# A change to a kernel

A Trainium2 kernel in Tile. Each change is traced through the code before it is run; then its result is given, and at the end why.

## The inputs

From the reference program:

~~~python
D_MODEL = 1024
BATCH = 1
SEQ = 1024
DEPTH = 1
CHUNK = 64
GLA_HEADS = 4
GLA_DK = 64
GLA_DV = 128
GLA_GATE_RANK = 16
GLA_TAU = 16.0
ATT_HEADS = 8
ATT_DH = 64
IDX_HEADS = 8
IDX_DH = 32
TOPK_MAX = 256
Q_BLOCK = CHUNK
REL_BUCKETS = 32
REL_MAX_DIST = 128
N_GROUPS = 4
EXPERTS_PER_GROUP = 8
N_EXPERTS = N_GROUPS * EXPERTS_PER_GROUP
EXPERT_TOPK = 2
D_EXPERT = 128
EPS = 1e-6
GLA_QK_W = GLA_HEADS * GLA_DK
GLA_V_W = GLA_HEADS * GLA_DV
ATT_W = ATT_HEADS * ATT_DH
IDX_Q_W = IDX_HEADS * IDX_DH
SPLITS = (GLA_QK_W, GLA_QK_W, GLA_V_W, GLA_V_W, GLA_GATE_RANK, ATT_W, ATT_W, ATT_W, IDX_Q_W, IDX_DH, IDX_HEADS, D_MODEL, D_MODEL)
D_IN = 2 * GLA_QK_W + 2 * GLA_V_W + GLA_GATE_RANK + 3 * ATT_W + IDX_Q_W + IDX_DH + IDX_HEADS + 2 * D_MODEL
kernel_name = 'hybrid_gla_dsa_hmoe_block'
_drawn_inputs = setup_inputs
def setup_inputs(seed: int = 0) -> dict:
    key = jax.random.key(seed)
    ks = jax.random.split(key, 20)
    f32 = jnp.float32
    def nrm(k, shape, scale):
        return jax.random.normal(k, shape, f32) * scale
    def gain(k, shape):
        return 1.0 + 0.02 * jax.random.normal(k, shape, f32)
    L = DEPTH
    return {
        'x': nrm(ks[0], (BATCH, SEQ, D_MODEL), 1.0),
        'g_mix': gain(ks[1], (L, D_MODEL)),
        'w_in': nrm(ks[2], (L, D_MODEL, D_IN), D_MODEL ** -0.5),
        'w_alpha2': nrm(ks[3], (L, GLA_GATE_RANK, GLA_QK_W), GLA_GATE_RANK ** -0.5),
        'b_alpha': nrm(ks[4], (L, GLA_QK_W), 0.1),
        'g_gla': gain(ks[5], (L, GLA_DV)),
        'w_br_gla': nrm(ks[6], (L, GLA_V_W, D_MODEL), GLA_V_W ** -0.5),
        'g_q': gain(ks[7], (L, ATT_DH)),
        'g_k': gain(ks[8], (L, ATT_DH)),
        'rel_bias': nrm(ks[9], (REL_BUCKETS, ATT_HEADS), 0.3),
        'w_br_att': nrm(ks[10], (L, ATT_W, D_MODEL), ATT_W ** -0.5),
        'w_out': nrm(ks[11], (L, D_MODEL, D_MODEL), D_MODEL ** -0.5),
        'g_ffn': gain(ks[12], (L, D_MODEL)),
        'w_rg': nrm(ks[13], (L, D_MODEL, N_GROUPS), D_MODEL ** -0.5),
        'b_rg': nrm(ks[14], (L, N_GROUPS), 0.01),
        'w_re': nrm(ks[15], (L, D_MODEL, N_EXPERTS), D_MODEL ** -0.5),
        'b_re': nrm(ks[16], (L, N_EXPERTS), 0.01),
        'w_gate': nrm(ks[17], (L, N_EXPERTS, D_MODEL, D_EXPERT), D_MODEL ** -0.5),
        'w_up': nrm(ks[18], (L, N_EXPERTS, D_MODEL, D_EXPERT), D_MODEL ** -0.5),
        'w_down': nrm(ks[19], (L, N_EXPERTS, D_EXPERT, D_MODEL), D_EXPERT ** -0.5),
    }
def setup_inputs(seed=0):
    import zlib
    import numpy as np
    out = dict(_drawn_inputs(seed))
    spreads = {}
    factors = {'g_gla': 2.875, 'g_q': 8.0, 'g_k': 8.0, 'b_rg': 10.686, 'b_re': 3.551, 'rel_bias': 3.717}
    for name, (base, spread) in spreads.items():
        noise = np.random.default_rng([zlib.crc32(name.encode()), seed]).standard_normal(out[name].shape)
        drawn = base * np.exp(spread * noise) if base else spread * noise
        out[name] = jnp.asarray(drawn.astype(out[name].dtype))
    for name, factor in factors.items():
        out[name] = (out[name] * factor).astype(out[name].dtype)
    return out
~~~

## The kernel

This version passes the check below. Parts that the changes do not touch are left out, as marked.

~~~python
import math
from contextlib import ExitStack
import numpy as np
import concourse.bass as bass
import concourse.tile as tile
from concourse import mybir
from concourse.bass import ds
from concourse._compat import with_exitstack
F32 = mybir.dt.float32
F32R = mybir.dt.float32r
BF16 = mybir.dt.bfloat16
I32 = mybir.dt.int32
AF = mybir.ActivationFunctionType
ALU = mybir.AluOpType
AX = mybir.AxisListType
PSUM = bass.MemoryType.PSUM
DRAM = bass.MemoryType.DRAM
SCHED = mybir.DependencyInfo(mybir.DependencyClass.NoSync, mybir.DependencyReason.SCHED_ONLY)
SYNC = mybir.DependencyInfo(mybir.DependencyClass.Sync, mybir.DependencyReason.SCHED_ONLY)
P = 128
G_KB, Q1_KB, TOP_KB = 92, 64, 51.5
T = 1024
D = 1024
NT = T // P
KT = D // P
H = 8
EPS = 1e-6
NEG = -1e30
SENT = -3.0e38
R = 96
OOB = 1 << 20
NE = 32
NB = 10
SLOTS = (NB + 1) * R
C_QA, C_KA, C_VA, C_RA, C_ALR = 0, 256, 512, 1024, 1536
C_QB, C_KB, C_VB, C_QI, C_GA, C_GB = 1552, 2064, 2576, 3088, 3384, 4408
def _bucket(rel):
    n = np.abs(rel)
    nf = np.maximum(n, 1).astype(np.float32)
    large = 8 + (np.log(nf / np.float32(8)) / np.float32(math.log(16.0)) * np.float32(8)).astype(np.int32)
    large = np.minimum(large, 15)
    return np.where(rel > 0, 16, 0) + np.where(n < 8, n, large)
_COLS = [("ident", P), ("suf", P), ("lt", P), ("ones", P), ("cmask", P), ("ind2", 2), ("iota_e", NE),
         ("tok", NT), ("tie8", 8), ("tie4", 4), ("thr", NB), ("pid", 1)]
_OFF = {}
# ... lines 46 to 49 left out
C_W = _o
def _constants():
    c = np.zeros((P, C_W), np.float32)
    p = np.arange(P)
    def put(name, v):
        o, w = _OFF[name]
        c[:, o:o + w] = v
# ... lines 57 to 72 left out
    oh[:, 512 + NE * NB:] = np.tile(np.arange(NB) + 1, NE)[None, :]
# ... lines 74 to 79 left out
def block_kernel(ctx, tc, x, g_mix, w_in, w_alpha2, b_alpha, g_gla, w_br_gla, g_q, g_k, rel_bias, w_br_att,
# ... lines 81 to 84 left out
    w_in, w_br_gla, w_br_att, w_out = w_in[0], w_br_gla[0], w_br_att[0], w_out[0]
    w_gate, w_up, w_down = w_gate[0], w_up[0], w_down[0]
    sb = ctx.enter_context(tc.tile_pool(name="sb", bufs=1))
    psA = ctx.enter_context(tc.tile_pool(name="psA", bufs=2, space=PSUM))
    psB = ctx.enter_context(tc.tile_pool(name="psB", bufs=3, space=PSUM))
    psC = ctx.enter_context(tc.tile_pool(name="psC", bufs=1, space=PSUM))
    drp = ctx.enter_context(tc.tile_pool(name="drp", bufs=1, space=DRAM))
    G = sb.tile([P, G_KB * 256], F32, name="G")
    q1s = ctx.enter_context(ExitStack())
    Q1 = q1s.enter_context(tc.tile_pool(name="q1", bufs=1, reuse_waits="tile")).tile([P, Q1_KB * 256], F32R, name="Q1")
    def V(kb, n, dt=F32):
        o = int(kb * 256)
        assert o + n <= G_KB * 256
        a = G[:, o:o + n]
        return a if dt is F32 else a.bitcast(dt)
    def Q(kb, n):
        return Q1[:, int(kb * 256):int(kb * 256) + n]
    phase = ctx.enter_context(ExitStack())
    def new_phase(name):
        phase.close()
        return phase.enter_context(tc.tile_pool(name=name, bufs=1, reuse_waits="tile"))
    def dump(name, ap):
        if name in dbg:
            nc.sync.dma_start(dbg[name], ap)
    def bankA(name):
        return psA.tile([P, 2, 512], F32, tag="A", name=name)
    def bankB(name):
        return psB.tile([P, 512], F32, tag="B", name=name)
    def bankC(name):
        return psC.tile([P, 512], F32, tag="C", name=name)
    def f(ap):
        return ap.bitcast(F32)
    cc = V(0, C_W)
    nc.sync.dma_start(cc, cst)
    def C(name):
        o, w = _OFF[name]
        return cc[:, o:o + w]
    ident = C("ident")
    co = [C_W]
    def small(n, dt=F32):
        o = co[0]
        co[0] += n
        assert co[0] <= 12 * 256, co[0]
        a = G[:, o:o + n]
        return a if dt is F32 else a.bitcast(dt)
    sm_i = {}
    def ring(name, n, bufs):
        if name not in sm_i:
            sm_i[name] = [[small(n) for _ in range(bufs)], 0]
        r = sm_i[name]
        r[1] += 1
        return r[0][(r[1] - 1) % bufs]
# ... lines 137 to 140 left out
    MAGIC = 0x5F3759DF
    def rsqrt(dst, ss, n, w):
        v, t, r = (ring(f"{k}_{w}", w, 2) for k in ("nv", "nt", "nr"))
        nc.vector.tensor_scalar(v, ss, 1.0 / n, EPS, op0=ALU.mult, op1=ALU.add)
        nc.vector.tensor_scalar(r.bitcast(I32), v.bitcast(I32), 1, None, op0=ALU.logical_shift_right)
        nc.vector.tensor_scalar(r.bitcast(I32), r.bitcast(I32), -1.0, float(MAGIC), op0=ALU.mult, op1=ALU.add)
        for k in range(3):
            nc.vector.tensor_mul(t, r, r)
            nc.vector.scalar_tensor_tensor(t, t, -0.5, v, op0=ALU.mult, op1=ALU.mult)
            nc.vector.scalar_tensor_tensor(dst if k == 2 else r, t, 1.5, r, op0=ALU.add, op1=ALU.mult)
    nc.scalar.preload_act_table_set("natural_log_exp_and_others")
    def rstd_of(dst, ss, n):
        nc.scalar.activation(dst, ss, AF.Ln, scale=1.0 / n, bias=epsc)
        nc.scalar.activation(dst, dst, AF.Exp, scale=-0.5)
    Q2t = new_phase("top1").tile([P, 32 * 256], F32R, name="Q2")
    side = ctx.enter_context(ExitStack())
    def new_side(name):
        side.close()
        return side.enter_context(tc.tile_pool(name=name, bufs=1, side="right", reuse_waits="tile"))
    def Q2(kb, n):
        return Q2t[:, int(kb * 256):int(kb * 256) + n]
    hnh = Q(0, 8192).rearrange("p (k t) -> p k t", k=KT)
    hnl = Q(32, 8192).rearrange("p (k t) -> p k t", k=KT)
    gmix = V(81, 1024)
    nc.sync.dma_start(gmix, g_mix.to_broadcast([P, D]))
    def wchunk(raw, hi, lo, kt, n, parts, eng=None):
        r3, hi, lo = (t.rearrange("p (k c) -> p k c", k=kt) for t in (raw, hi, lo))
        c0 = 0
        for src, w in parts:
            nc.sync.dma_start(r3[:, :, c0:c0 + w], src.rearrange("(k p) c -> p k c", p=P))
            c0 += w
        nc.scalar.activation(hi, r3, AF.Copy)
        (eng or nc.vector).tensor_sub(lo, r3, f(hi))
        return hi, lo
    def mm3(o, kt, lh, ll, rh, rl):
        seq = []
        for k in range(kt):
            seq += [(lh(k), rh(k)), (lh(k), rl(k)), (ll(k), rh(k))]
        for i, (a, b) in enumerate(seq):
            nc.tensor.matmul(o, a, b, start=(i == 0), stop=(i == len(seq) - 1))
    def tcproj(o, i, wh, wl, c0, n):
        s = slice(i * P, (i + 1) * P)
        mm3(o, KT, lambda k: hnh[:, k, s], lambda k: hnl[:, k, s],
            lambda k: wh[:, k, c0:c0 + n], lambda k: wl[:, k, c0:c0 + n])
    wslot = [0]
    def next_w(kt, n, parts):
        b = 16 * (wslot[0] % 2)
        wslot[0] += 1
        eng = nc.gpsimd if wslot[0] > 8 else None
        return wchunk(V(29, kt * n), Q2(b, kt * n), Q2(b + 8, kt * n), kt, n, parts, eng)
    IW = 312
    s1 = new_side("side1")
    KL = 5
    rawi, wih = (t.rearrange("p (k c) -> p k c", k=KT) for t in (V(29, KT * IW), Q2(0, KT * IW)))
    wils = [t.rearrange("p (k c) -> p k c", c=IW) for t in (Q2(9.75, KL * IW), s1.tile([P, (KT - KL) * IW], F32R, name="wil")[:, :])]
# ... lines 196 to 213 left out
    kist = s1.tile([P, 1024], F32R, name="kist")[:, :]
    qst = [s1.tile([P, 1024], F32R, name=f"qs{j}") for j in range(2)]
# ... lines 216 to 220 left out
        ts_ = slice(i * P, (i + 1) * P)
# ... lines 222 to 226 left out
        rs = ring("rs", 1, 2)
        rstd_of(rs, ss, D)
        nc.vector.scalar_tensor_tensor(xs, xt, rs, gmix, op0=ALU.mult, op1=ALU.mult)
        pt = bankA(f"xT{i}")
# ... lines 231 to 235 left out
        pp = bankB(f"pidx{i}")
# ... lines 237 to 256 left out
        la = V(89, 256)
        nc.scalar.activation(la, pz[:, :256], AF.Abs)
        nc.scalar.activation(la, la, AF.Exp, scale=-1.0)
        nc.scalar.activation(la, la, AF.Ln, bias=onec)
# ... lines 261 to 275 left out
    for i in range(2, NT):
        W = (i + 1) * P
# ... lines 278 to 285 left out
        nc.vector.tensor_sub(qs[64:], pq[64:], f(qs[64:]))
        npc = 1 if W <= 512 else 2
        wp = W // npc
        scv = sc[i].rearrange("p (a w) -> p a w", a=npc)
        for h in range(H):
            pS = bankA(f"pS{i}_{h}")
            for a in range(npc):
                nc.tensor.matmul(pS[:, a, :wp], qs[:, h, :], kist[:, a * wp:(a + 1) * wp], start=True, stop=True)
            rl = V(81 + 4 * (nrl % 2), W).rearrange("p (a w) -> p a w", a=npc)
            nrl += 1
            nc.scalar.activation(rl, pS[:, :npc, :wp], AF.Relu)
            if h == 0:
                nc.vector.tensor_scalar(scv, rl, wisc[:, i, 0:1], None, op0=ALU.mult)
            else:
                nc.vector.scalar_tensor_tensor(scv, rl, wisc[:, i, h:h + 1], scv, op0=ALU.mult, op1=ALU.add)
        nc.gpsimd.memset(sc[i][:64, W - 64:], NEG)
        dump(f"sc{i}", sc[i])
    if stop == "idx":
        return
    wh, wl = next_w(KT, 256, [(w_in[:, C_KA:C_KA + 256], 256)])
    for i in range(NT):
        pp = bankB(f"pk{i}")
        tcproj(pp[:, :256], i, wh, wl, 0, 256)
        nc.vector.tensor_mul(Et[:, i, :], pp[:, :256], Et[:, i, :])
    wh, wl = next_w(KT, 256, [(w_in[:, C_QA:C_QA + 256], 256)])
    for a in range(2):
        for th in range(2):
            pp = bankB(f"pqa{a}{th}")
            cs, t2 = slice(a * P, (a + 1) * P), slice(th * 512, th * 512 + 512)
            mm3(pp, KT, lambda k: wh[:, k, cs], lambda k: wl[:, k, cs], lambda k: hnh[:, k, t2], lambda k: hnl[:, k, t2])
            nc.scalar.activation(qT[:, a, t2], pp, AF.Copy, scale=0.125)
    vo = V(39, 4096).rearrange("p (i c) -> p i c", i=NT)
    for a in range(2):
        wh, wl = next_w(KT, 256, [(w_in[:, C_VA + 256 * a:C_VA + 256 * a + 256], 256)])
        for i in range(NT):
            pp = bankB(f"pv{a}{i}")
            tcproj(pp[:, :256], i, wh, wl, 0, 256)
            nc.scalar.activation(vo[:, i, a * 256:(a + 1) * 256], pp[:, :256], AF.Copy)
    sprev = V(55, 256)
    nc.gpsimd.memset(sprev, 0.0)
    for i in range(NT):
        if i % 4 == 0:
            oss = ring("oss", 16, 2).rearrange("p (i h) -> p i h", i=4)
        po = bankA(f"po{i}")
        pov = po[:, :, :256].rearrange("p b (a d) -> p a b d", a=2)
        for s in range(2):
            c = 2 * i + s
            r64 = slice(64 * s, 64 * s + 64)
            pu = bankC(f"pu{c}")
            for h in range(4):
                a, hh = divmod(h, 2)
                nc.tensor.matmul(pu[64 * hh:64 * hh + 64, a * P:(a + 1) * P], Et[r64, i, h * 64:(h + 1) * 64],
                                 vo[r64, i, h * P:(h + 1) * P], start=True, stop=True)
            sn = V(55 + 1 + (c % 3), 256)
            for a in range(2):
                nc.vector.scalar_tensor_tensor(sn[:, a * P:(a + 1) * P], sprev[:, a * P:(a + 1) * P],
                                               dec[:, a, c:c + 1], pu[:, a * P:(a + 1) * P], op0=ALU.mult, op1=ALU.add)
            sprev = sn
            for h in range(4):
                a, hh = divmod(h, 2)
                d64 = slice(64 * hh, 64 * hh + 64)
                nc.tensor.matmul(po[r64, hh, a * P:(a + 1) * P], qT[d64, a, c * 64:(c + 1) * 64],
                                 sn[d64, a * P:(a + 1) * P], start=True, stop=True)
        jk = V(81 + 2 * (i % 2), 512)
        nc.scalar.activation(jk.rearrange("p (a b d) -> p a b d", a=2, b=2), pov, AF.Square)
        nc.scalar.activation(vo[:, i, :].rearrange("p (a b d) -> p a b d", a=2, b=2), pov, AF.Copy)
        nc.vector.tensor_reduce(oss[:, i % 4, :], jk.rearrange("p (h d) -> p h d", h=4), axis=AX.X, op=ALU.add)
        if i % 4 == 3:
            rs = ring("rs16", 16, 2)
            rsqrt(rs, oss.rearrange("p i h -> p (i h)"), 128, 16)
            v4 = vo[:, i - 3:i + 1, :].rearrange("p i (h d) -> p (i h) d", h=4)
            nc.vector.tensor_mul(v4, v4, rs[:, :, None].to_broadcast([P, 16, P]))
    oTd = drp.tile([512, T], F32, name="oTd")
    nr = 0
    for a in range(2):
        wh, wl = next_w(KT, 256, [(w_in[:, C_RA + 256 * a:C_RA + 256 * a + 256], 256)])
        for i in range(NT):
            pp = bankB(f"pra{a}{i}")
            tcproj(pp[:, :256], i, wh, wl, 0, 256)
            th = V(85 + nr % 2, 256)
            t2 = V(87 + nr % 2, 256)
            nr += 1
            nc.scalar.activation(th, pp[:, :256], AF.Tanh, scale=0.5)
            nc.vector.scalar_tensor_tensor(t2, th, 1.0, pp[:, :256], op0=ALU.add, op1=ALU.mult)
            vv = vo[:, i, a * 256:(a + 1) * 256]
            nc.vector.tensor_mul(vv, vv, t2)
            if a == 1:
                pt = bankC(f"poT{i}").rearrange("p (h t) -> p h t", h=4)
                for h in range(4):
                    nc.tensor.transpose(pt[:, h, :], vo[:, i, h * P:(h + 1) * P], ident)
                ot = V(59 + 2 * (i % 2), 512).rearrange("p (h t) -> p h t", h=4)
                nc.scalar.activation(ot, pt, AF.Copy, scale=ggl)
                nc.sync.dma_start(oTd.rearrange("(h d) t -> d h t", h=4)[:, :, i * P:(i + 1) * P], ot)
    dump("oT", oTd.rearrange("(h d) t -> d h t", h=4))
    if stop == "gla":
        return
    rb = small(8)
    nc.sync.dma_start(rb[:32], rel_bias)
    ohs = V(89, 384)
    nc.sync.dma_start(ohs[:32], onehot[:32, :384])
    pl = bankC("plut")
    nc.tensor.matmul(pl[:8, :384], rb[:32, :8], ohs[:32, :384], start=True, stop=True)
    lut = V(90.5, 384)
    nc.vector.tensor_copy(lut[:8], pl[:8, :384])
    lutd = drp.tile([8, 384], F32, name="lutd")
    nc.sync.dma_start(lutd, lut[:8])
    s2 = new_side("side2")
    Tb = s2.tile([P, 2048], F32, name="Tb").rearrange("p (h s) -> p h s", h=H)
    rb2 = s2.tile([P, 1024], F32, name="rbc")[:, :]
    rbct = [rb2[:, :512], rb2[:, 512:]]
    PT3 = s2.tile([P, 1024], F32, name="PT3")[:, :]
    sm0 = [s2.tile([P, P], F32, name=f"sm0{j}")[:, :] for j in range(6)]
    la = lutd[:, :]
    flip = sm0[0]
    bandt = [rb2, PT3]
    nc.sync.dma_start(flip, onehot[:, 384:512])
    for j in range(2):
        nc.sync.dma_start(bandt[j].rearrange("p (h s) -> p h s", h=4),
                          bass.AP(tensor=la.tensor, offset=la.offset + 4 * 384 * j, ap=[[1, P], [384, 4], [1, 256]]))
    for j in range(4):
        pf = bankB(f"pflip{j}")
        nc.tensor.matmul(pf, flip, bandt[j // 2][:, 512 * (j % 2):512 * (j % 2) + 512], start=True, stop=True)
        nc.scalar.activation(Tb[:, 2 * j:2 * j + 2, :], pf.rearrange("p (h s) -> p h s", h=2), AF.Copy)
    nc.vector.tensor_tensor(Tb[:, :, P:], Tb[:, :, P:], C("cmask")[:, None, :].to_broadcast([P, H, P]), op=ALU.add)
    dump("Tb", Tb)
    gd = [drp.tile([D, T], F32, name=f"gd{g}") for g in range(2)]
    ng = 0
    for g, c0 in ((0, C_GA), (1, C_GB)):
        for c4 in range(4):
            wh, wl = next_w(KT, 256, [(w_in[:, c0 + 256 * c4:c0 + 256 * c4 + 256], 256)])
            for a in range(2):
                pg = bankA(f"pg{g}{c4}{a}")
                cs = slice(a * P, (a + 1) * P)
                for th in range(2):
                    t2 = slice(th * 512, th * 512 + 512)
                    mm3(pg[:, th, :], KT, lambda k: wh[:, k, cs], lambda k: wl[:, k, cs],
                        lambda k: hnh[:, k, t2], lambda k: hnl[:, k, t2])
                tg = V((81, 85, 59)[ng % 3], 1024)
                ng += 1
                nc.scalar.activation(tg, pg.rearrange("p a b -> p (a b)"), AF.Tanh, scale=0.5)
                nc.sync.dma_start(gd[g][(2 * c4 + a) * P:(2 * c4 + a + 1) * P, :], tg)
    kf = V(55, 4096).rearrange("p (i c) -> p i c", i=NT)
    qf = V(71, 4096).rearrange("p (i c) -> p i c", i=NT)
    vf = V(39, 4096).rearrange("p (i c) -> p i c", i=NT)
    kst = Q(0, 8192).rearrange("p (h t) -> p h t", h=H)
    qhh, qlo = ([hnl[:, :, (2 * j + m) * P:(2 * j + m + 1) * P] for j in range(2)] +
                [Q(32 + 8 * j + 4 * m, 1024).rearrange("p (h t) -> p h t", h=H) for j in range(2)] * 3 for m in range(2))
    PTt = [V(29, 1024), V(33, 1024), V(87, 1024), PT3]
    atf = kf.rearrange("p i (a t) -> p i a t", a=4)
    lohi = (slice(0, 64), slice(64, P))
    def prep(i):
        ts_ = slice(i * P, (i + 1) * P)
        for src, g8, isk in ((kf, gk8, True), (qf, gq8, False)):
            pk = bankB(f"p{'k' if isk else 'q'}T{i}").rearrange("p (a t) -> p a t", a=4)
            for a in range(4):
                nc.tensor.transpose(pk[:, a, :], src[:, i, a * P:(a + 1) * P], ident)
            for j, r in enumerate(lohi):
                if isk:
                    hi, hi2, lo = kst[:64, j::2, ts_], None, kst[64:, j::2, ts_]
                else:
                    hi, hi2, lo = qhh[i][:64, j::2, :], qhh[i][64:, j::2, :], qlo[i][:64, j::2, :]
                nc.scalar.activation(hi, pk[r], AF.Copy, scale=g8[r])
                if hi2 is not None:
                    nc.scalar.activation(hi2, pk[r], AF.Copy, scale=g8[r])
                nc.vector.scalar_tensor_tensor(lo, pk[r], g8[:64], f(hi), op0=ALU.mult, op1=ALU.subtract)
    cnt = {"sm": 0, "sm0": 0, "band": 0, "pt": 0}
    def nxt(name, tiles):
        cnt[name] += 1
        return tiles[(cnt[name] - 1) % len(tiles)]
    rs8s, sms, pavs = {}, {}, {}
    def logits(i, h):
        W = (i + 1) * P
        nb = min(W, 256)
        n1 = W - nb
        pieces = {640: [(0, 0, 384), (1, 384, 256)]}.get(W, [(0, 0, min(W, 512))] + ([(1, 512, W - 512)] if W > 512 else []))
        band = Tb[:, h, 256 - nb:]
        if i >= 2:
            band = nxt("band", bands)
            nc.gpsimd.tensor_tensor(band, Tb[:, h, :], sc[i][:, n1:], op=ALU.add)
        pS = bankA(f"pL{i}_{h}")
        for (b, n0, n) in pieces:
            nc.tensor.matmul(pS[:, b, :n], qhh[i][:, h, :], kst[:, h, n0:n0 + n], start=True, stop=False)
            nc.tensor.matmul(pS[:, b, :n], qlo[i][:64, h, :], kst[:64, h, n0:n0 + n], start=False, stop=True)
        sf = pS.rearrange("p a b -> p (a b)")
        sm = nxt("sm", smt) if i else nxt("sm0", sm0)
        sms[i, h] = sm
        nm = ring("nm", 2, 4)
        b0 = 512 if W == 640 else n1
        if n1:
            nc.vector.tensor_tensor_reduce(out=sm[:, :n1], in0=sf[:, :n1], in1=sc[i][:, :n1], scale=-1.0, scalar=bigc,
                                           op0=ALU.add, op1=ALU.min, accum_out=nm[:, 0:1])
        nc.vector.tensor_tensor_reduce(out=sm[:, n1:W], in0=sf[:, b0:b0 + nb], in1=band, scale=-1.0,
                                       scalar=nm[:, 0:1] if n1 else bigc, op0=ALU.add, op1=ALU.min,
                                       accum_out=nm[:, 1:2])
        if i not in rs8s:
            rs8s[i] = ring("rs8", 8, 2)
        nc.scalar.activation(sm[:, :W], sm[:, :W], AF.Exp, scale=-1.0, bias=nm[:, 1:2], accum_out=rs8s[i][:, h:h + 1])
    def ptrans(i, h):
        PT = nxt("pt", PTt).rearrange("p (b t) -> p b t", b=8)
        sm = sms.pop((i, h))
        for b0 in range(0, i + 1, 4):
            n = min(4, i + 1 - b0)
            pt = bankB(f"pPT{i}_{h}_{b0}").rearrange("p (b t) -> p b t", b=4)
            for b in range(n):
                nc.tensor.transpose(pt[:, b, :], sm[:, (b0 + b) * P:(b0 + b + 1) * P], ident)
            if (b0 // 4 + h) % 2:
                nc.scalar.activation(PT[:, b0:b0 + n, :], pt[:, :n, :], AF.Copy)
            else:
                nc.vector.tensor_copy(PT[:, b0:b0 + n, :], pt[:, :n, :])
        return PT
    def values(i, hp, PTs):
        if hp == 0:
            pavs[i] = bankC(f"pav{i}").rearrange("p (a t) -> p a t", a=4)
        for b in range(i + 1):
            for hh in range(2):
                h = 2 * hp + hh
                nc.tensor.matmul(pavs[i][64 * hh:64 * hh + 64, hp, :], vf[:, b, h * 64:(h + 1) * 64], PTs[hh][:, b, :],
                                 start=(b == 0), stop=(b == i))
        if hp < 3:
            return
        at = atf[:, i]
        nc.scalar.activation(at, pavs[i], AF.Copy)
        rec = ring("rec8", 8, 2)
        nc.vector.reciprocal(rec, rs8s[i])
        rbc = rbct[i % 2]
        nc.vector.tensor_copy(rbc.rearrange("p (h d) -> p h d", h=H), rec[:, :, None].to_broadcast([P, H, 64]))
        prb = bankB(f"prb{i}").rearrange("p (a t) -> p a t", a=4)
        for a in range(4):
            nc.tensor.transpose(prb[:, a, :], rbc[:, a * P:(a + 1) * P], ident)
        nc.vector.tensor_mul(at, at, prb)
    pairs = [(i, hp) for i in range(NT) for hp in range(4)]
    steps = 0
    def step():
        nonlocal steps
        i, hp = pairs[steps]
        steps += 1
        PTs = []
        for hh in range(2):
            if steps < len(pairs):
                i2, hp2 = pairs[steps]
                logits(i2, 2 * hp2 + hh)
            PTs.append(ptrans(i, 2 * hp + hh))
        values(i, hp, PTs)
        if hp == 1 and 1 <= i < NT - 1:
            prep(i + 1)
    def start(j):
        if j in (2, 4):
            prep(j // 2 - 1)
        if j == 5:
            logits(0, 0)
            logits(0, 1)
        if j in (6, 7):
            step()
    nj = 0
    for dst, c0, isv in ((kf, C_KB, False), (qf, C_QB, False), (vf, C_VB, True)):
        for a in range(2):
            wh, wl = next_w(KT, 256, [(w_in[:, c0 + 256 * a:c0 + 256 * a + 256], 256)])
            for i in range(NT):
                pp = bankB(f"pqkv{c0}_{a}_{i}")
                tcproj(pp[:, :256], i, wh, wl, 0, 256)
                dd = dst[:, i, a * 256:(a + 1) * 256]
                if isv:
                    nc.scalar.activation(dd, pp[:, :256], AF.Copy)
                    if a == 1:
                        start(i)
                    continue
                if i == 0:
                    qss = ring("qss", 32, 2).rearrange("p (i h) -> p i h", i=NT)
                nc.scalar.activation(dd, pp[:, :256], AF.Copy)
                for h in range(4):
                    jk = V(87 + nj % 4, 64)
                    nj += 1
                    nc.scalar.activation(jk, dd[:, 64 * h:64 * h + 64], AF.Square, accum_out=qss[:, i, h:h + 1])
            if not isv:
                rs = ring("rs32", 32, 2)
                rsqrt(rs, qss.rearrange("p i h -> p (i h)"), 64, 32)
                d4 = dst[:, :, a * 256:(a + 1) * 256].rearrange("p i (h d) -> p i h d", h=4)
                nc.vector.tensor_mul(d4, d4, rs.rearrange("p (i h) -> p i h", i=NT)[:, :, :, None].to_broadcast([P, NT, 4, 64]))
    dump("qf", qf)
    dump("kf", kf)
    dump("vf", vf)
    for i in range(2, NT):
        for r in range(32):
            m8 = ring("m8", 8, 2)
            nc.vector.max(out=m8, in_=sc[i])
            nc.vector.match_replace(out=sc[i], in_to_replace=m8, in_values=sc[i], imm_value=SENT)
        nc.vector.tensor_scalar(sc[i], sc[i], SENT, NEG, op0=ALU.not_equal, op1=ALU.mult)
        dump(f"mk{i}", sc[i])
    if stop == "sel":
        return
    p3 = new_phase("top2")
    smt = [p3.tile([P, 1024], F32, name=f"sm{j}")[:, :] for j in range(6)]
    bands = [p3.tile([P, 256], F32, name=f"band{j}")[:, :] for j in range(8)]
    while steps < len(pairs):
        step()
    for i in range(NT):
        dump(f"at{i}", atf[:, i])
    if stop == "att":
        return
    side.close()
    p4 = new_phase("top3")
    wbt = [p4.tile([P, 2048], F32R, name=f"wb{j}") for j in range(2)]
    atht = p4.tile([P, 4096], F32R, name="ath")
    atlt = p4.tile([P, 4096], F32R, name="atl")
    oTh, oTl, ath, atl = (t.rearrange("p (h t) -> p h t", h=4) for t in (Q(48, 4096), Q(0, 4096), atht, atlt))
    for h in range(4):
        o4 = V(71 + 4 * h, 1024)
        nc.sync.dma_start(o4, oTd[h * P:(h + 1) * P, :])
        nc.scalar.activation(oTh[:, h, :], o4, AF.Copy)
        nc.vector.tensor_sub(oTl[:, h, :], o4, f(oTh[:, h, :]))
    woh, wol = ([Q(o, 4096).rearrange("p (k c) -> p k c", k=KT) for o in oo] for oo in ((16, 0), (32, 48)))
    mxt = [V(76 + 4 * i if i < 4 else 44 + 4 * i, 1024).rearrange("p (k t) -> p k t", k=KT) for i in range(NT)]
    mxhalf = [V(o, 4096).rearrange("p (i k t) -> p i k t", i=4, k=KT) for o in (76, 60)]
    nw = 0
    ngt = 0
    ntm = 0
    for g in range(2):
        bh, bl, wsrc = ((oTh, oTl, w_br_gla), (ath, atl, w_br_att))[g]
        for c4 in range(4):
            wh, wl = wchunk(V(12 + 4 * (nw % 2), 1024), wbt[nw % 2][:, :1024], wbt[nw % 2][:, 1024:], 4, 256, [(wsrc[:, 256 * c4:256 * c4 + 256], 256)])
            nw += 1
            if nw == 1:
                for i in range(NT):
                    ts_ = slice(i * P, (i + 1) * P)
                    nc.scalar.activation(ath[:, :, ts_], atf[:, i], AF.Copy)
                    nc.vector.tensor_sub(atl[:, :, ts_], atf[:, i], f(ath[:, :, ts_]))
            for a in range(2):
                ct = 2 * c4 + a
                cs = slice(a * P, (a + 1) * P)
                tg = V((20, 29, 33)[ngt % 3], 1024)
                ngt += 1
                nc.sync.dma_start(tg, gd[g][ct * P:(ct + 1) * P, :])
                for th in range(2):
                    t2 = slice(th * 512, th * 512 + 512)
                    pp = bankB(f"py{g}{ct}{th}")
                    mm3(pp, 4, lambda k: wh[:, k, cs], lambda k: wl[:, k, cs], lambda k: bh[:, k, t2], lambda k: bl[:, k, t2])
                    m = mxhalf[th][:, :, ct, :]
                    pp4, tg4 = (t.rearrange("p (i t) -> p i t", i=4) for t in (pp[:, :], tg[:, t2]))
                    if g == 0:
                        nc.vector.scalar_tensor_tensor(m, tg4, 1.0, pp4, op0=ALU.add, op1=ALU.mult)
                    else:
                        tm = V(24.5 + 2 * (ntm % 2), 512).rearrange("p (i t) -> p i t", i=4)
                        ntm += 1
                        nc.vector.scalar_tensor_tensor(tm, tg4, 1.0, pp4, op0=ALU.add, op1=ALU.mult)
                        nc.gpsimd.tensor_add(m, m, tm)
            if g == 1:
                hf, cs = c4 // 2, slice(256 * (c4 % 2), 256 * (c4 % 2) + 256)
                raw = V((37, 45)[c4 % 2], 2048).rearrange("p (k c) -> p k c", k=KT)
                nc.sync.dma_start(raw, w_out[:, 256 * c4:256 * c4 + 256].rearrange("(k p) c -> p k c", p=P))
                nc.scalar.activation(woh[hf][:, :, cs], raw, AF.Copy)
                nc.vector.tensor_sub(wol[hf][:, :, cs], raw, f(woh[hf][:, :, cs]))
    phase.close()
    xp = ctx.enter_context(tc.tile_pool(name="xp", bufs=1, side="right", reuse_waits="tile"))
    raws = [(t[:, :2048], t[:, 2048:]) for t in [xp.tile([P, 3072], F32, name="rawx")]]
    p5s = ctx.enter_context(ExitStack())
    p5 = p5s.enter_context(tc.tile_pool(name="top4", bufs=1, side="right", reuse_waits="tile"))
    mh, ml = ([p5.tile([P, 1024], F32R, name=f"{n}{j}").rearrange("p (k t) -> p k t", k=KT) for j in range(2)] for n in ("mh", "ml"))
    x1t = [p5.tile([P, 1024], F32, name=f"x1{j}")[:, :] for j in range(3)]
    h2t = [V(53, 1024), p5.tile([P, 1024], F32, name="h2b")[:, :]]
    hTt = p5.tile([P, 1024], F32, name="hT")
    tab = drp.tile([SLOTS * NE, 2], I32, name="tab")
# ... lines 647 to 655 left out
    nc.sync.dma_start(wr[:, :, 4:36], w_re[0].rearrange("(k p) c -> p k c", p=P))
    nc.sync.dma_start(br[:, 0:4], b_rg.to_broadcast([P, 4]))
    nc.sync.dma_start(br[:, 4:36], b_re.to_broadcast([P, 32]))
    gT = small(KT)
    nc.sync.dma_start(gT, g_ffn.rearrange("a (k p) -> p (a k)", p=P))
    nc.vector.tensor_mul(wr, wr, gT[:, :, None].to_broadcast([P, KT, 36]))
    lg = V(22.05, NT * 36).rearrange("p (i c) -> p i c", i=NT)
    nc.sync.dma_start(gffn, g_ffn.to_broadcast([P, D]))
    h2d = drp.tile([T, D], F32, name="h2d")
    moe = Moe(nc, tc, V, C, bankA, bankB, bankC, drp, h2d, out, lg, tab, onehot, w_gate, w_up, w_down, ident, raws)
    def split_mix(i):
        nc.scalar.activation(mh[i % 2], mxt[i], AF.Copy)
        nc.vector.tensor_sub(ml[i % 2], mxt[i], f(mh[i % 2]))
        nc.sync.dma_start(x1t[i % 3], x[i * P:(i + 1) * P, :])
    pws = {}
    def project(i, hf):
        if hf == 0:
            pws[i] = bankA(f"pw{i}")
        mm3(pws[i][:, hf, :], KT, lambda k: mh[i % 2][:, k, :], lambda k: ml[i % 2][:, k, :],
            lambda k: woh[hf][:, k, :], lambda k: wol[hf][:, k, :])
    def norm_route(i):
        ts_ = slice(i * P, (i + 1) * P)
        x1, h2 = x1t[i % 3], h2t[i % 2]
        hT = hTt.rearrange("p (k t) -> p k t", k=KT)
        plg = bankC(f"plg{i}")
        ss = ring("ss2", 2, 2)
        pw = pws.pop(i)
        for hf in range(2):
            xh = x1[:, 512 * hf:512 * hf + 512]
            if hf:
                nc.vector.scalar_tensor_tensor(xh, pw[:, hf, :], 0.5, xh, op0=ALU.mult, op1=ALU.add)
            pt = bankB(f"ph{i}{hf}").rearrange("p (b t) -> p b t", b=4)
            for k in range(4):
                nc.tensor.transpose(pt[:, k, :], xh[:, k * P:(k + 1) * P], ident)
            nc.scalar.activation(hT[:, 4 * hf:4 * hf + 4, :], pt, AF.Copy)
            for k in range(4 * hf, 4 * hf + 4):
                q = nc.tensor.matmul(plg[:, :36], hT[:, k, :], wr[:, k, :], start=(k == 0), stop=(k == KT - 1))
            nc.scalar.activation(h2[:, 512 * hf:512 * hf + 512], xh, AF.Square, accum_out=ss[:, hf:hf + 1])
        moe.logits_mm = q
        nc.gpsimd.dma_start(out[ts_, :], x1)
        dump(f"x1_{i}", x1)
        rs = ring("rs", 1, 2)
        nc.vector.tensor_add(ss[:, 0:1], ss[:, 0:1], ss[:, 1:2])
        rsqrt(rs, ss[:, 0:1], D, 1)
        nc.vector.scalar_tensor_tensor(lg[:, i, :], plg[:, :36], rs, br, op0=ALU.mult, op1=ALU.add)
        def rows(late=None):
            q = nc.vector.scalar_tensor_tensor(h2, x1, rs, gffn, op0=ALU.mult, op1=ALU.mult)
            if late:
                after(q, late)
            nc.gpsimd.dma_start(h2d[ts_, :], h2)
        return rows
    def after(late, early):
        tc.add_manual_dep(late.ins, early.ins.name, SCHED, reason="order of issue")
    split_mix(0)
    for i in range(NT):
# ... lines 711 to 713 left out
        if i in (3, 6):
            moe.raws.append((V(76, 2048), V(84, 1024)) if i == 3 else (V(60, 2048), V(88, 1024)))
            moe.load(len(moe.raws) - 1)
        if i:
            norm_route(i - 1)()
        xh = x1t[i % 3][:, :512]
        nc.vector.scalar_tensor_tensor(xh, pws[i][:, 0, :], 0.5, xh, op0=ALU.mult, op1=ALU.add)
        project(i, 1)
        if i and i % 2 == 0:
# ... lines 723 to 725 left out
    vp = phase.enter_context(tc.tile_pool(name="vp", bufs=1, reuse_waits="tile"))
# ... lines 727 to 734 left out
    vp2 = p5s.enter_context(tc.tile_pool(name="vp2", bufs=1, side="right", reuse_waits="tile"))
# ... lines 736 to 739 left out
class Moe:
    def __init__(self, nc, tc, V, C, bankA, bankB, bankC, drp, h2d, out, lg, tab, onehot, w_gate, w_up, w_down, ident, raws):
        for k, v in list(locals().items()):
            if k != "self":
# ... lines 744 to 756 left out
    def keep(self, m):
        a = self.V(self.ko / 256, m)
        self.ko += m
        assert self.ko <= 20.75 * 256
        return a
    def load(self, j, wg=None, wu=None, wd=None, late=None):
# ... lines 763 to 769 left out
        if late:
            self.tc.add_manual_dep(q.ins, late.ins.name, SYNC, reason="the tokens' rows come first")
# ... lines 772 to 774 left out
    def route(self, i0, i1, early=None):
        nc, C, V = self.nc, self.C, self.V
# ... lines 777 to 780 left out
        def big(*shape):
            m = int(np.prod(shape))
            a = V(bo[0] / 256, m)
            bo[0] += m
            assert bo[0] <= end
            if len(shape) == 1:
                return a
            names = "abcd"[:len(shape)]
            return a.rearrange(f"p ({' '.join(names)}) -> p {' '.join(names)}",
                               **{names[j]: shape[j] for j in range(len(shape))})
        def bc(ap, shape):
            return ap.to_broadcast(shape)
        lg = self.lg[:, i0:i1, :]
        gl, el = lg[:, :, 0:4], lg[:, :, 4:36].rearrange("p i (g e) -> p i g e", g=4)
        tt = big(n)
        def first_max(dst, src, tie, w, m):
            nc.vector.tensor_reduce(m, src, axis=AX.X, op=ALU.max)
            nc.vector.tensor_tensor(dst, src, bc(m[:, :, None], [P, n, w]), op=ALU.is_equal)
            nc.vector.tensor_mul(dst, dst, bc(tie[:, None, :], [P, n, w]))
            nc.vector.tensor_reduce(tt, dst, axis=AX.X, op=ALU.max)
            nc.vector.tensor_tensor(dst, dst, bc(tt[:, :, None], [P, n, w]), op=ALU.is_equal)
# ... lines 802 to 810 left out
        s1, s2 = big(n, 4, 8), big(n, 4, 8)
# ... lines 812 to 818 left out
        pp = self.bankC(f"prank{i0}")
        for i in range(n):
            s = slice(i * NE, (i + 1) * NE)
            q = nc.tensor.matmul(pp[:, s], C("lt"), cnf[:, i, :], start=True, stop=False)
            if early:
                self.tc.add_manual_dep(q.ins, early.ins.name, SCHED, reason="order of issue")
            nc.tensor.matmul(pp[:, s], C("ones"), self.cum[:, i0 + i, :], start=False, stop=True)
        ex, gs, dd, w12 = big(n, 4), big(n), big(n), big(2, n)
# ... lines 827 to 831 left out
        nc.vector.scalar_tensor_tensor(gs, dd, 1.0, gs, op0=ALU.add, op1=ALU.mult)
# ... lines 833 to 856 left out
    def finish_routing(self, dump):
        nc, C, V, tab = self.nc, self.C, self.V, self.tab
# ... lines 859 to 863 left out
        def big(m):
            o[0] += m
            assert o[0] <= 18.5 * 256
            return V(o[0] / 256 - m / 256, m)
# ... lines 868 to 885 left out
        lstd = self.drp.tile([P, 4], I32, name="lstd")
# ... lines 887 to 890 left out
    def begin(self, vp):
        n0 = len(self.raws)
        self.raws += [(t[:, :2048], t[:, 2048:]) for t in [vp.tile([P, 3072], F32, name=f"raw{j}") for j in range(3)]]
        for j in range(n0, len(self.raws)):
            self.load(j)
        self.XG = [vp.tile([P, 1024], F32, name=f"xg{j}")[:, :] for j in range(4)]
        for t in self.XG:
            self.nc.gpsimd.memset(t, 0.0)
    def run(self, vp, stop):
        nc, tc, V, ident = self.nc, self.tc, self.V, self.ident
        NR, XG = len(self.raws), self.XG
        AC = [V(o, 1024) for o in (68, 72, 53, 12)][:4]
        HD = [V(57 + 1.5 * j, 384) for j in range(2)]
        WG, XT = ([[vp.tile([P, m], F32R, name=f"{nm}{j}{q}")[:, :] for q in "hl"] for j in range(2)]
                  for nm, m in (("wg", 2048), ("xt", KT * R)))
        def split(j, raw, late=False):
            hi, lo = WG[j % 2]
            for n in range(2):
                s = slice(1024 * n, 1024 * n + 1024)
                nc.scalar.activation(hi[:, s], raw[0][:, s], AF.Copy)
                q = nc.vector.tensor_sub(lo[:, s], raw[0][:, s], hi[:, s].bitcast(F32))
                if late:
                    tc.add_manual_dep(q.ins, self.routed.ins.name, SCHED, reason="routing first")
        def mm3(o, pairs):
            seq = [q for (lh, ll), (rh, rl) in pairs for q in ((lh, rh), (lh, rl), (ll, rh))]
            for i, (a, b) in enumerate(seq):
                nc.tensor.matmul(o, a, b, start=(i == 0), stop=(i == len(seq) - 1))
        done = {}
        def gather_x(j, idx):
            return nc.gpsimd.indirect_dma_start(out=XG[j % 4][:R], out_offset=None, in_=self.h2d,
                                         in_offset=bass.IndirectOffsetOnAxis(ap=idx, axis=0),
                                         bounds_check=T - 1, oob_is_err=False)
        def xpose(j):
            pt = self.bankA(f"pxg{j}").rearrange("p a (b t) -> p (a b) t", b=4)
            xg = XG[j % 4]
            for k in range(KT):
                nc.tensor.transpose(pt[:, k, :R], xg[:R, k * P:(k + 1) * P], ident[:R, :R])
            xh, xl = (t.rearrange("p (k t) -> p k t", k=KT) for t in XT[j % 2])
            nc.scalar.activation(xh, pt[:, :, :R], AF.Copy)
            nc.vector.tensor_sub(xl, pt[:, :, :R], xh.bitcast(F32))
        def gate_up(j):
            w = [t.rearrange("p (k c) -> p k c", k=KT) for t in WG[j % 2]]
            x = [t.rearrange("p (k t) -> p k t", k=KT) for t in XT[j % 2]]
            pg = self.bankB(f"pgu{j}")
            mm3(pg[:R, :256], [([t[:, k, :] for t in x], [t[:, k, :] for t in w]) for k in range(KT)])
            th, hd = HD[j % 2][:, 0:P], HD[j % 2][:, P:2 * P]
            nc.scalar.activation(th[:R], pg[:R, :P], AF.Tanh, scale=0.5)
            nc.vector.scalar_tensor_tensor(hd[:R], th[:R], 1.0, pg[:R, :P], op0=ALU.add, op1=ALU.mult)
            nc.vector.tensor_mul(hd[:R], hd[:R], pg[:R, P:256])
        def hid_T(j):
            hd, hT = HD[j % 2][:, P:2 * P], HD[j % 2][:, 2 * P:3 * P]
            ph = self.bankC(f"phd{j}")
            nc.tensor.transpose(ph[:, :R], hd[:R], ident[:R, :R])
            nc.scalar.activation(hT[:, :R], ph[:, :R], AF.Copy)
        def down(j, raw, wgt):
            hT = HD[j % 2][:, 2 * P:3 * P]
            for half in range(2):
                py = self.bankB(f"py{j}{half}")
                s = slice(512 * half, 512 * half + 512)
                nc.tensor.matmul(py[:R], hT[:, :R], raw[1][:, s], start=True, stop=True)
                av = AC[j % 4][:R, s]
                if half:
                    nc.scalar.activation(av, py[:R], AF.Copy, scale=wgt)
                else:
                    nc.vector.tensor_scalar(av, py[:R], wgt, None, op0=ALU.mult)
        def scatter(j, idx):
            return nc.gpsimd.indirect_dma_start(out=self.out, out_offset=bass.IndirectOffsetOnAxis(ap=idx, axis=0),
                                                in_=AC[j % 4][:R], in_offset=None, bounds_check=T - 1, oob_is_err=False,
                                                compute_op=ALU.add)
        def apart(a, g):
            for q in range(4):
                if q != g:
                    for b in done.get(q, []):
                        tc.declare_no_dep(a.ins, b.ins, reason="tokens of another group")
            done.setdefault(g, []).append(a)
# ... lines 966 to 1009 left out
_INS = ['x', 'g_mix', 'w_in', 'w_alpha2', 'b_alpha', 'g_gla', 'w_br_gla', 'g_q', 'g_k', 'rel_bias', 'w_br_att', 'w_out',
        'g_ffn', 'w_rg', 'b_rg', 'w_re', 'b_re', 'w_gate', 'w_up', 'w_down']
_OUTS = [((1, 1024, 1024), 'float32')]
def kernel(**inputs):
# ... lines 1014 to 1021 left out
    for name, a in feeds:
        arrays[f"in_{name}_dram"] = a
        args.append(nc.dram_tensor(f"in_{name}_dram", a.shape, _mybir.dt.from_np(a.dtype), kind="ExternalInput").ap())
    for i, (shape, dtype) in enumerate(_OUTS):
        dt = _mybir.dt.from_np(np.dtype(dtype))
        args.append(nc.dram_tensor(f"out_{i}_dram", shape, dt, kind="ExternalOutput").ap())
# ... lines 1028 to 1033 left out
~~~

## The check

Each version is built for the chip and then run in the instruction-level simulator with its race detector on. The run must end, and the outputs must be finite and agree with the reference within bounds. A version can fail by a data race, a semaphore race, a deadlock, NaN or inf, wrong values, a read of memory that it has not written, or a refusal by the build. The simulator fills memory that was never written with NaN and refuses most reads of bytes that still belong to an earlier tile. Tile gives a tile its slot at its first write; tiles of one tag take their slots in the order in which the code first writes them, while other ready work may be reordered; a deadlock over slots is found when the kernel is built.

## Change 1, to the kernel above

~~~diff
--- before.py
+++ after.py
@@ -393,25 +393,26 @@
     Tb = s2.tile([P, 2048], F32, name="Tb").rearrange("p (h s) -> p h s", h=H)
     rb2 = s2.tile([P, 1024], F32, name="rbc")[:, :]
     rbct = [rb2[:, :512], rb2[:, 512:]]
-    PT3 = s2.tile([P, 1024], F32, name="PT3")[:, :]
-    sm0 = [s2.tile([P, P], F32, name=f"sm0{j}")[:, :] for j in range(6)]
-    la = lutd[:, :]
-    flip = sm0[0]
-    bandt = [rb2, PT3]
-    nc.sync.dma_start(flip, onehot[:, 384:512])
-    for j in range(2):
-        nc.sync.dma_start(bandt[j].rearrange("p (h s) -> p h s", h=4),
-                          bass.AP(tensor=la.tensor, offset=la.offset + 4 * 384 * j, ap=[[1, P], [384, 4], [1, 256]]))
-    for j in range(4):
-        pf = bankB(f"pflip{j}")
-        nc.tensor.matmul(pf, flip, bandt[j // 2][:, 512 * (j % 2):512 * (j % 2) + 512], start=True, stop=True)
-        nc.scalar.activation(Tb[:, 2 * j:2 * j + 2, :], pf.rearrange("p (h s) -> p h s", h=2), AF.Copy)
-    nc.vector.tensor_tensor(Tb[:, :, P:], Tb[:, :, P:], C("cmask")[:, None, :].to_broadcast([P, H, P]), op=ALU.add)
-    dump("Tb", Tb)
+    sm7 = s2.tile([P, 7 * 256], F32, name="sm7")[:, :]
+    sm0 = bands = [sm7[:, 256 * j:256 * j + 256] for j in range(7)]
     gd = [drp.tile([D, T], F32, name=f"gd{g}") for g in range(2)]
     ng = 0
     for g, c0 in ((0, C_GA), (1, C_GB)):
         for c4 in range(4):
+            if (g, c4) == (0, 2):
+                la = lutd[:, :]
+                flip = sm7[:, 1024:1152]
+                bandt = [rb2, sm7[:, :1024]]
+                nc.sync.dma_start(flip, onehot[:, 384:512])
+                for j in range(2):
+                    nc.sync.dma_start(bandt[j].rearrange("p (h s) -> p h s", h=4),
+                                      bass.AP(tensor=la.tensor, offset=la.offset + 4 * 384 * j, ap=[[1, P], [384, 4], [1, 256]]))
+                for j in range(4):
+                    pf = bankB(f"pflip{j}")
+                    nc.tensor.matmul(pf, flip, bandt[j // 2][:, 512 * (j % 2):512 * (j % 2) + 512], start=True, stop=True)
+                    nc.scalar.activation(Tb[:, 2 * j:2 * j + 2, :], pf.rearrange("p (h s) -> p h s", h=2), AF.Copy)
+                nc.vector.tensor_tensor(Tb[:, :, P:], Tb[:, :, P:], C("cmask")[:, None, :].to_broadcast([P, H, P]), op=ALU.add)
+                dump("Tb", Tb)
             wh, wl = next_w(KT, 256, [(w_in[:, c0 + 256 * c4:c0 + 256 * c4 + 256], 256)])
             for a in range(2):
                 pg = bankA(f"pg{g}{c4}{a}")
@@ -428,9 +429,8 @@
     qf = V(71, 4096).rearrange("p (i c) -> p i c", i=NT)
     vf = V(39, 4096).rearrange("p (i c) -> p i c", i=NT)
     kst = Q(0, 8192).rearrange("p (h t) -> p h t", h=H)
-    qhh, qlo = ([hnl[:, :, (2 * j + m) * P:(2 * j + m + 1) * P] for j in range(2)] +
-                [Q(32 + 8 * j + 4 * m, 1024).rearrange("p (h t) -> p h t", h=H) for j in range(2)] * 3 for m in range(2))
-    PTt = [V(29, 1024), V(33, 1024), V(87, 1024), PT3]
+    qhh, qlo = ([hnl[:, :, (2 * j + m) * P:(2 * j + m + 1) * P] for j in range(2)] * 4 for m in range(2))
+    PTt = [V(29, 1024), V(33, 1024), V(87, 1024)]
     atf = kf.rearrange("p i (a t) -> p i a t", a=4)
     lohi = (slice(0, 64), slice(64, P))
     def prep(i):
@@ -448,7 +448,7 @@
                 if hi2 is not None:
                     nc.scalar.activation(hi2, pk[r], AF.Copy, scale=g8[r])
                 nc.vector.scalar_tensor_tensor(lo, pk[r], g8[:64], f(hi), op0=ALU.mult, op1=ALU.subtract)
-    cnt = {"sm": 0, "sm0": 0, "band": 0, "pt": 0}
+    cnt = {"sm": 0, "sm0": 0, "band": 2, "pt": 0}
     def nxt(name, tiles):
         cnt[name] += 1
         return tiles[(cnt[name] - 1) % len(tiles)]
@@ -467,7 +467,7 @@
             nc.tensor.matmul(pS[:, b, :n], qhh[i][:, h, :], kst[:, h, n0:n0 + n], start=True, stop=False)
             nc.tensor.matmul(pS[:, b, :n], qlo[i][:64, h, :], kst[:64, h, n0:n0 + n], start=False, stop=True)
         sf = pS.rearrange("p a b -> p (a b)")
-        sm = nxt("sm", smt) if i else nxt("sm0", sm0)
+        sm = nxt("sm", smt) if i > 1 else nxt("sm0", sm0)
         sms[i, h] = sm
         nm = ring("nm", 2, 4)
         b0 = 512 if W == 640 else n1
@@ -528,27 +528,14 @@
         values(i, hp, PTs)
         if hp == 1 and 1 <= i < NT - 1:
             prep(i + 1)
-    def start(j):
-        if j in (2, 4):
-            prep(j // 2 - 1)
-        if j == 5:
-            logits(0, 0)
-            logits(0, 1)
-        if j in (6, 7):
-            step()
     nj = 0
-    for dst, c0, isv in ((kf, C_KB, False), (qf, C_QB, False), (vf, C_VB, True)):
+    for dst, c0 in ((kf, C_KB), (qf, C_QB)):
         for a in range(2):
             wh, wl = next_w(KT, 256, [(w_in[:, c0 + 256 * a:c0 + 256 * a + 256], 256)])
             for i in range(NT):
                 pp = bankB(f"pqkv{c0}_{a}_{i}")
                 tcproj(pp[:, :256], i, wh, wl, 0, 256)
                 dd = dst[:, i, a * 256:(a + 1) * 256]
-                if isv:
-                    nc.scalar.activation(dd, pp[:, :256], AF.Copy)
-                    if a == 1:
-                        start(i)
-                    continue
                 if i == 0:
                     qss = ring("qss", 32, 2).rearrange("p (i h) -> p i h", i=NT)
                 nc.scalar.activation(dd, pp[:, :256], AF.Copy)
@@ -556,11 +543,22 @@
                     jk = V(87 + nj % 4, 64)
                     nj += 1
                     nc.scalar.activation(jk, dd[:, 64 * h:64 * h + 64], AF.Square, accum_out=qss[:, i, h:h + 1])
-            if not isv:
-                rs = ring("rs32", 32, 2)
-                rsqrt(rs, qss.rearrange("p i h -> p (i h)"), 64, 32)
-                d4 = dst[:, :, a * 256:(a + 1) * 256].rearrange("p i (h d) -> p i h d", h=4)
-                nc.vector.tensor_mul(d4, d4, rs.rearrange("p (i h) -> p i h", i=NT)[:, :, :, None].to_broadcast([P, NT, 4, 64]))
+            rs = ring("rs32", 32, 2)
+            rsqrt(rs, qss.rearrange("p i h -> p (i h)"), 64, 32)
+            d4 = dst[:, :, a * 256:(a + 1) * 256].rearrange("p i (h d) -> p i h d", h=4)
+            nc.vector.tensor_mul(d4, d4, rs.rearrange("p (i h) -> p i h", i=NT)[:, :, :, None].to_broadcast([P, NT, 4, 64]))
+    wv = [next_w(KT, 256, [(w_in[:, C_VB + 256 * a:C_VB + 256 * a + 256], 256)]) for a in range(2)]
+    for m, (a, i) in enumerate((a, 2 * g + j) for g in range(4) for a in range(2) for j in range(2)):
+        pp = bankB(f"pv{i}_{a}")
+        tcproj(pp[:, :256], i, *wv[a], 0, 256)
+        nc.scalar.activation(vf[:, i, a * 256:(a + 1) * 256], pp[:, :256], AF.Copy)
+        if m in (4, 7):
+            prep(m // 5)
+        if m == 7:
+            logits(0, 0)
+            logits(0, 1)
+        if 9 <= m:
+            step()
     dump("qf", qf)
     dump("kf", kf)
     dump("vf", vf)
@@ -575,7 +573,7 @@
         return
     p3 = new_phase("top2")
     smt = [p3.tile([P, 1024], F32, name=f"sm{j}")[:, :] for j in range(6)]
-    bands = [p3.tile([P, 256], F32, name=f"band{j}")[:, :] for j in range(8)]
+    PTt += [p3.tile([P, 1024], F32, name=f"PT{j}")[:, :] for j in range(2)]
     while steps < len(pairs):
         step()
     for i in range(NT):
@@ -587,12 +585,13 @@
     wbt = [p4.tile([P, 2048], F32R, name=f"wb{j}") for j in range(2)]
     atht = p4.tile([P, 4096], F32R, name="ath")
     atlt = p4.tile([P, 4096], F32R, name="atl")
-    oTh, oTl, ath, atl = (t.rearrange("p (h t) -> p h t", h=4) for t in (Q(48, 4096), Q(0, 4096), atht, atlt))
+    oTh = hnl[:, :, 512:].rearrange("p (h a) t -> p h a t", a=2)
+    oTl, ath, atl = (t.rearrange("p (h a t) -> p h a t", h=4, a=2) for t in (Q(0, 4096), atht, atlt))
     for h in range(4):
-        o4 = V(71 + 4 * h, 1024)
-        nc.sync.dma_start(o4, oTd[h * P:(h + 1) * P, :])
-        nc.scalar.activation(oTh[:, h, :], o4, AF.Copy)
-        nc.vector.tensor_sub(oTl[:, h, :], o4, f(oTh[:, h, :]))
+        o4 = V(71 + 4 * h, 1024).rearrange("p (a t) -> p a t", a=2)
+        nc.sync.dma_start(o4, oTd[h * P:(h + 1) * P, :].rearrange("d (a t) -> d a t", a=2))
+        nc.scalar.activation(oTh[:, h], o4, AF.Copy)
+        nc.vector.tensor_sub(oTl[:, h], o4, f(oTh[:, h]))
     woh, wol = ([Q(o, 4096).rearrange("p (k c) -> p k c", k=KT) for o in oo] for oo in ((16, 0), (32, 48)))
     mxt = [V(76 + 4 * i if i < 4 else 44 + 4 * i, 1024).rearrange("p (k t) -> p k t", k=KT) for i in range(NT)]
     mxhalf = [V(o, 4096).rearrange("p (i k t) -> p i k t", i=4, k=KT) for o in (76, 60)]
@@ -606,9 +605,9 @@
             nw += 1
             if nw == 1:
                 for i in range(NT):
-                    ts_ = slice(i * P, (i + 1) * P)
-                    nc.scalar.activation(ath[:, :, ts_], atf[:, i], AF.Copy)
-                    nc.vector.tensor_sub(atl[:, :, ts_], atf[:, i], f(ath[:, :, ts_]))
+                    th, ts_ = i // 4, slice(i % 4 * P, i % 4 * P + P)
+                    nc.scalar.activation(ath[:, :, th, ts_], atf[:, i], AF.Copy)
+                    nc.vector.tensor_sub(atl[:, :, th, ts_], atf[:, i], f(ath[:, :, th, ts_]))
             for a in range(2):
                 ct = 2 * c4 + a
                 cs = slice(a * P, (a + 1) * P)
@@ -618,7 +617,7 @@
                 for th in range(2):
                     t2 = slice(th * 512, th * 512 + 512)
                     pp = bankB(f"py{g}{ct}{th}")
-                    mm3(pp, 4, lambda k: wh[:, k, cs], lambda k: wl[:, k, cs], lambda k: bh[:, k, t2], lambda k: bl[:, k, t2])
+                    mm3(pp, 4, lambda k: wh[:, k, cs], lambda k: wl[:, k, cs], lambda k: bh[:, k, th, :], lambda k: bl[:, k, th, :])
                     m = mxhalf[th][:, :, ct, :]
                     pp4, tg4 = (t.rearrange("p (i t) -> p i t", i=4) for t in (pp[:, :], tg[:, t2]))
                     if g == 0:
~~~

### Trace

1. The hunks in order.
- Hunk 1: `PT3` and six `sm0` tiles become one tile `sm7` of 7×256 columns, named both `sm0` and `bands`. The `Tb` build moves to `(g, c4) == (0, 2)`, with `flip` and `bandt[1]` in `sm7`.
- Hunk 2: `qhh`/`qlo` use only columns 0..511 of `hnl`, alternating by `i % 2`. `PTt` drops to 3 buffers.
- Hunk 3: `cnt["band"]` starts at 2.
- Hunk 4: `sm0` now serves `i` = 0 and 1.
- Hunks 5 and 6: `start` goes. The V projection gets its own loop with both weight chunks `wv` resident and 7 early `step()` calls.
- Hunk 7: `top2` loses `bands` and gains two `PT` tiles.
- Hunks 8 to 10: `oTh` moves to `hnl[:, :, 512:]`; `oTl`, `ath`, `atl` are viewed as `(h a t)`.

2. Space. `side2` was 8+4+4+3 = 19 KiB and is now 8+4+7 = 19 KiB. `top2` was 24+8 = 32 KiB and is now 24+8 = 32 KiB. Both totals are equal.

3. `Tb` build. `bandt[1]` is columns 0..1023 of `sm7`, `flip` is 1024..1151: disjoint, both written by DMA before the `pflip` matmuls. The earlier `pg` tiles use tag A, `pf` uses tag B and is freed by its own copy. `Tb` is complete long before `logits(0, 0)`.

4. The V loop. Order of (a, i): m0 (0,0), m1 (0,1), m2 (1,0), m3 (1,1), m4 (0,2), m5 (0,3), m6 (1,2), m7 (1,3), m8 (0,4), m9 (0,5), m10 (1,4), m11 (1,5), m12 (0,6), m13 (0,7), m14 (1,6), m15 (1,7). The two `next_w` calls alternate `wslot`, so the chunks sit at `Q2` offsets 0 and 16 KiB, apart. Both stage through `V(29, 2048)`, which `PTt[0]` and `PTt[1]` overwrite only from m9, after both splits are traced.

5. Do the `prep` writes destroy `hn` columns still needed? `prep(0)` at m4 writes `kst[:, :, 0:128]`, which is `hnh` tile 0, and `hnl` columns 0..255, tiles 0 and 1. Their last readers are m2 and m3. `prep(7 // 5 = 1)` comes after the m7 projection and writes `hnh` tile 1 and `hnl` columns 256..511, tiles 2 and 3, last read at m6 and m7. Steps run at m9..m15, so pairs 0..6: (0,0)..(0,3), (1,0), (1,1), (1,2). Pair 5 is (1,1), at m14, and calls `prep(2)`: `hnh` tile 2 and `hnl` columns 0..255 again, all finished. m15 reads tile 7 of both, untouched.

6. `qhh` rotation. `prep(i+1)` at pair (i,1) overwrites the buffer of `i-1`, whose last `logits` came at pair (i-1,2). The logits of `i` heads 6, 7 at pair (i,2) read the other buffer. The first use of `i+1` is at pair (i,3), after the write.

7. Do early steps touch names or data not ready? Step s computes the logits of pair s+1; step 6 computes (1,3). So only `i` ≤ 1 occurs, which with `i > 1` false takes `sm0`, reads no `sc` (`n1` = 0, `band` from `Tb`) and never names `smt`. W = 256 fits a 256-column slot. `values(1, hp)` reads `vf` tiles 0, 1, written by m0..m3. `values(0, 3)` at m12 writes `atf[:, 0]` over `kf` tile 0, consumed by `prep(0)`.

8. `sm0` ring, 7 slots. Allocation n takes slot n % 7, n = 8i+h. Within a step: logits(new 0), ptrans(old 0), logits(new 1), ptrans(old 1): at most 3 live. (1,6) is n = 14, slot 0; (1,7) is n = 15, slot 1. They are read in step 7, pair (1,3), after the selection. That step runs `logits(2,0)` first: `band` count 2 gives slot 2, then `ptrans(1,6)` reads slot 0, `logits(2,1)` takes slot 3, `ptrans(1,7)` reads slot 1. The start value `"band": 2` keeps the bands off slots 0 and 1 until they wrap, five bands later.

9. `PTt` ring. Early: 3 buffers, two per step: (0,1), (2,0), (1,2), and so on; the two are distinct, and each is consumed by `values` in the same step, traced before the next overwrite. After 14 uses the list grows to 5 in place; step 7 takes 14 % 5 = 4 and 15 % 5 = 0. Any two consecutive counts differ mod 5. The new `PT` tiles are written in blocks `0..i` by `ptrans` and read in the same blocks. `V(87, 1024)` overlaps `qf` not at all (71..87 KiB) and the `jk` scratch is finished.

10. PSUM slots. Tag B has 3 slots: `pp` is copied out before `prep` or `step`; `pt`, `pk`, `prb` are each freed by a reader traced directly after. Tag C has one slot: `pav0` is held from m9 to m12, `pav1` from m13 through step 7, across the selection. No other C tile is requested meanwhile. Step 7 needs `smt` and `PT1` from `top2`, which waits for the release of `Q2`; its last readers, the m14 and m15 matmuls, need only a B slot. No cycle forms. Inside `values`, start is set at `b == 0` per `hp` on disjoint partition halves; the Trainium skill, "PSUM — Partial Sum Buffer", states that this clears bits and not data, so finished `hp` columns survive, and each group closes within one call.

11. `oTh` view. `hnl[:, :, 512:]` is [P, 8, 512]; splitting k into (h, a) is a split of one dim, strides 2048, 1024, 1. `oTh[:, h]` is [P, 2, 512], matching `o4`. `bh[:, k, th, :]` gives tokens `th*512..`, contiguous 512. For the contiguous tiles, `(h a t)` equals the old `h t` layout; `i` = 5 gives th 1, columns 128..255, token 640. `oTh` avoids columns 0..511, where `qhh`/`qlo` live.

12. Does `w_out` staging clobber `oTh`? `wol` is `Q(32)` and `Q(48)`, covering all of `hnl`; `woh[1]` is `Q(0)`, over `oTl`. These writes stand under `if g == 1`, after all g = 0 matmuls that read `oTh` and `oTl`. `wol[0]` at `Q(32)` now also overlaps `oTh`, a write after read inside tile `Q1`, with different strides; Tile tracks it through the access history. Every read column of `wol` is rewritten first, 256 per `c4`. All views stay `F32R`, written by ScalarE or VectorE.

13. Removed block: `start` held no explicit waits; no semaphore is written by hand in the diff. The lines defining `sc`, `gk8`, `bigc` are left out; the early path uses them no differently in kind.

14. Weighing. No overwrite precedes a needed read in trace order, space is unchanged, and no slot cycle appears. The riskiest new accesses are the band write into `sm7` while (1,6), (1,7) are pending, closed by `"band": 2`, and `prep(1)` over `hnl` tiles 2, 3, closed by `if m in (4, 7)` following the m7 projection. A residual risk is a build refusal or a missed strided dependency. The forecast is a pass.

Verdict before the run: it passes the check (chance of passing: 85 in 100).

### Result

The version passed the check.

## Why change 1 passed

A near version produced NaN or inf:

~~~text
NonfiniteError: dt.float32@x11_7183_set:[[1024, 128], [1, 512]]_acted has 65536 nonfinite elements, 100%
~~~

From that version to this one:

~~~diff
--- before.py
+++ after.py
@@ -449,5 +449,5 @@
                     nc.scalar.activation(hi2, pk[r], AF.Copy, scale=g8[r])
                 nc.vector.scalar_tensor_tensor(lo, pk[r], g8[:64], f(hi), op0=ALU.mult, op1=ALU.subtract)
-    cnt = {"sm": 0, "sm0": 0, "band": 0, "pt": 0}
+    cnt = {"sm": 0, "sm0": 0, "band": 2, "pt": 0}
     def nxt(name, tiles):
         cnt[name] += 1
~~~

`bands` and `sm0` are now the same seven slots of `sm7`, with separate counters. `sm0` allocation n = 8i+h takes slot n % 7, so the probabilities of (1,6) and (1,7), n = 14 and 15, sit in slots 0 and 1 until the step for pair (1,3). That step traces `logits(2,0)`, `ptrans(1,6)`, `logits(2,1)`, `ptrans(1,7)`. With `"band": 2` the two bands go to slots 2 and 3.

With `"band": 0`, `nc.gpsimd.tensor_tensor(band, Tb[:, h, :], sc[i][:, n1:], op=ALU.add)` overwrites slot 0, then slot 1, each before its `ptrans`. Tile orders accesses as traced, so this is no race. Heads 6 and 7 of token tile 1 use a band holding `NEG` = -1e30 mask entries as probabilities.

The huge values pass through `w_br_att` and `w_out` into `x1t[1]`, named `x11`, first used by token tile 1. The message counts 65536 = 128×512 elements, one half `xh`. The instruction is likely the `AF.Square` in `norm_route`, where about 1e30 squared overflows fp32.

The rule comes from the code: a slot may be rewritten only after its last reader is traced. In the original kernel `bands` were separate `top2` tiles, so 0 was safe. The chip: not run.

The trace in hindsight. Step 8 decided it: slots 0 and 1 for n = 14 and 15, slots 2 and 3 for the first bands. It did not run the start value 0 through to the overflow in `x11`; the near version's run supplies that. Step 13 rested on left-out lines (`sc`, `gk8`, `bigc`), and its "no differently in kind" was a guess. Step 12 assumed that Tile tracks the strided overlap of `wol[0]` with `oTh`. The pass settles both doubts of step 14, build refusal and a missed strided dependency, for the build and the simulator only.

To carry over. When two rings with separate counters share the same slots, list which slots still hold unread data when the second ring starts. Check its start index against them in traced order.
